# A change to a kernel

A Trainium2 kernel in Tile. Each change is traced through the code before it is run; then its result is given, and at the end why.

## The inputs

From the reference program:

~~~python
D_MODEL = 1024
BATCH = 1
SEQ = 512
DEPTH = 1
N_MEM = 256
GDN_HEADS = 8
GDN_DK = 128
GDN_DV = 128
GDN_KW = GDN_HEADS * GDN_DK
GDN_VW = GDN_HEADS * GDN_DV
SHORT_CONV = 4
CHUNK = 64
CONV_CH = D_MODEL
CONV_WIDTH = 31
XATTN_HEADS = 4
XATTN_HD = D_MODEL // XATTN_HEADS
D_FF = 2816
QKV_W = 2 * GDN_KW + GDN_VW
IN_SIZES = (QKV_W, GDN_VW, GDN_HEADS, GDN_HEADS, 2 * CONV_CH, 2 * D_MODEL)
IN_WIDTH = QKV_W + GDN_VW + 2 * GDN_HEADS + 2 * CONV_CH + 2 * D_MODEL
DN_ALPHA = (2 * DEPTH) ** 0.25
DN_BETA = (8 * DEPTH) ** -0.25
LN_EPS = 1e-5
RMS_EPS = 1e-6
_first_inputs = first_inputs
_narrow_inputs = first_inputs
HEAD_DIM = 64
RET_HEADS = 8
NSA_HEADS = 8
NSA_KV_HEADS = 2
NSA_GROUP = NSA_HEADS // NSA_KV_HEADS
D_RET = RET_HEADS * HEAD_DIM
D_NSA = NSA_HEADS * HEAD_DIM
D_MIX = D_RET + D_NSA
D_KV = NSA_KV_HEADS * HEAD_DIM
N_BRANCH = 3
RET_CHUNK = 128
ROPE_THETA = 10000.0
CMP_BLOCK = 32
CMP_STRIDE = 16
CMP_HIDDEN = 256
SLC_BLOCK = 64
SLC_TOPK = 16
EPS = 1e-6
def setup_inputs(seed=0):
    out = dict(first_inputs(seed))
    for name, value in second_inputs(seed + 1).items():
        if name != "x":
            out[name + "_2"] = value
    for name, value in third_inputs(seed + 2).items():
        if name != "x":
            out[name + "_3"] = value
    return out
def setup_inputs(seed=0):
    import zlib
    import numpy as np
    out = dict(_drawn_inputs(seed))
    spreads = {}
    factors = {'b_gate_3': 8.0}
    for name, (base, spread) in spreads.items():
        noise = np.random.default_rng([zlib.crc32(name.encode()), seed]).standard_normal(out[name].shape)
        drawn = base * np.exp(spread * noise) if base else spread * noise
        out[name] = __import__('jax').numpy.asarray(drawn.astype(out[name].dtype))
    for name, factor in factors.items():
        out[name] = (out[name] * factor).astype(out[name].dtype)
    return out
~~~

## The kernel

This version passes the check below. Parts that the changes do not touch are left out, as marked.

~~~python
# ... lines 1 to 6 stand in the diff
from concourse import mybir
from concourse._compat import with_exitstack
FT = mybir.dt.float32
FR = mybir.dt.float32r
AF = mybir.ActivationFunctionType
OP = mybir.AluOpType
AX = mybir.AxisListType
PSUM = bass.MemoryType.PSUM
DRAM = bass.MemoryType.DRAM
T = 512
D = 1024
FF = 2816
ALPHA = 2.0 ** 0.25
LN_EPS = 1e-5
# ... lines 21 to 28 stand in the diff
def shape_constants():
    f32 = np.float32
    p = np.arange(128)[:, None]
    j = np.arange(128)[None, :]
# ... lines 33 to 37 left out
    for i, b in enumerate((16, 32)):
        m[4 + i] = (p // (2 * b) == j // (2 * b)) & ((p // b) % 2 == 1) & ((j // b) % 2 == 0)
    m[6] = np.where(j <= p, 0.0, NEG)
    squares = np.ascontiguousarray(m.transpose(1, 0, 2))
# ... lines 42 to 44 left out
    decay = np.where(diff >= 0, np.exp(log_g[:, None, None] * np.maximum(diff, 0)), 0.0) * 0.125
    decay = decay.astype(f32)
# ... lines 47 to 71 left out
    return {
        "k_squares": squares, "k_decay": decay, "k_rope": np.ascontiguousarray(rope.astype(f32)),
# ... lines 74 to 76 left out
class Act:
    def __init__(self, make, per=2):
        self.make, self.per, self.tiles = make, per, {}
    def pair(self, i):
        if i not in self.tiles:
            self.tiles[i] = (self.make(), self.make())
        return self.tiles[i]
    def hi(self, k):
        return self.pair(k // self.per)[0][:, k % self.per]
    def lo(self, k):
        return self.pair(k // self.per)[1][:, k % self.per]
@with_exitstack
# ... lines 89 to 94 stand in the diff
        return f"{x}{n_names[0]}"
    cpool = ctx.enter_context(tc.tile_pool(name="cpool", bufs=1))
    ypool = ctx.enter_context(tc.tile_pool(name="ypool", bufs=6))
    dpool = ctx.enter_context(tc.tile_pool(name="dpool", bufs=1, space=DRAM))
    rpool = ctx.enter_context(tc.tile_pool(name="rpool", bufs=1))
    wpool = ctx.enter_context(tc.tile_pool(name="wpool", bufs=1, side="right"))
    xpool = ctx.enter_context(tc.tile_pool(name="xpool", bufs=4, side="right"))
    now = {"lo": V, "dq": S, ("sb", "wr"): (rpool, 2), ("sb", "wh"): (wpool, 4), ("sb", "wl"): (wpool, 4)}
    class room:
        def __init__(self, upper=(), **tags):
            self.sides = {"left": tags, "right": dict(upper)}
        def __enter__(self):
            self.stack = ExitStack()
            self.before = {t: now.get(("sb", t)) for tags in self.sides.values() for t in tags}
            for side, tags in self.sides.items():
                if tags:
                    pool = self.stack.enter_context(tc.tile_pool(name=nm("sb"), bufs=1, side=side, reuse_waits="tile"))
                    now.update({("sb", t): (pool, n) for t, n in tags.items()})
# ... lines 113 to 120 left out
        at = 0
# ... lines 122 to 125 left out
    def work(tag, shape, dt=FT):
        pool, n = now["sb", tag]
        return pool.tile(list(shape), dt, tag=tag, name=nm(tag), bufs=n)
    def slot(dt=FR, shape=(128, 2, T), tag="m"):
        return work(tag, shape, dt)
    def xslot():
        return xpool.tile([128, 4, T], FR, tag="x", name=nm("x"))
    def t2(shape=(128, T), dt=FT):
        return work("t2", shape, dt)
    def t1(shape=(128, 128), dt=FT):
        return ypool.tile(list(shape), dt, tag="t1", name=nm("t1"))
    def tiny(shape, tag="tiny"):
        return ypool.tile(list(shape), FT, tag=tag, name=nm(tag), bufs=24 if tag == "tiny" else 6)
    def bank(shape=(128, T), tag="pj"):
        turn = turns[tag]
        i = turn[0] + turn[2] % turn[1]
        turn[2] += 1
# ... lines 143 to 169 stand in the diff
                pass
    def seq(*gens):
        for g in gens:
            yield from g
    def interleave(*weighted):
        live = [[g, w, 0.0] for g, w in weighted]
        while live:
            it = min(live, key=lambda e: e[2] / e[1])
            before = pe_ns[0]
            try:
                next(it[0])
            except StopIteration:
                live.remove(it)
# ... lines 183 to 214 stand in the diff
    V.memset(nhalf, -0.5)
    cols = {}
    def columns(rows):
        r = t1()
        V.memset(r, 0.0)
        at = 0
        for key, src in rows:
            n, w = src.shape
            S.dma_start(r[at:at + n, :w], src)
            cols[key] = at
            at += n
        p = tbank((128, T))
        PE.transpose(p[:, :128], r, ident)
        c = cpool.tile([128, 128], FT, name=nm("cols"))
        A.copy(c, p[:, :128])
        for key, src in rows:
            cols[key] = c[:, cols[key]:cols[key] + src.shape[0]]
# ... lines 232 to 236 left out
        S.dma_start(t, bass.AP(tensor=ap.tensor, offset=ap.offset, ap=[[0, 128], [1, n]]))
# ... lines 238 to 241 left out
        S.dma_start(t, bass.AP(tensor=ap.tensor, offset=ap.offset, ap=[[0, 128], [1, D]]))
        return t
    def dram_w(name):
        ap = a[name]
        return ap.rearrange("o r c -> (o r) c") if len(ap.shape) == 3 else ap
    def split(src, hi, lo, eng=None):
        A.copy(hi, src)
        (eng or V).tensor_sub(lo, src, hi.bitcast(FT))
    def wload(src, k0, kn, c0, cn, eng=None):
        n = kn * cn
        raw, hi, lo = work("wr", (128, 1024)), work("wh", (128, 1024), FR), work("wl", (128, 1024), FR)
        rv, hv, lv = (t[:, :n].rearrange("p (k c) -> p k c", k=kn) for t in (raw, hi, lo))
        now["dq"].dma_start(rv, src[k0 * 128:(k0 + kn) * 128, c0:c0 + cn].rearrange("(k p) c -> p k c", p=128))
        split(raw[:, :n], hi[:, :n], lo[:, :n], eng or now["lo"])
        return hv, lv
# ... lines 257 to 264 left out
    def inv_sqrt(o, x, scale, eps, n):
        V.tensor_scalar(o, x, scale, eps, OP.mult, OP.add)
        G.tensor_tensor(o, o, nhalf[:, :n], OP.pow)
# ... lines 268 to 277 left out
    def feature_proj(src, c0, nf, act, nk, consume, tag="pj", group=2):
        f = 0
        while f < nf:
            n = min(group, nf - f)
            ps = [bank(tag=tag) for _ in range(n)]
            step = 8 // n if nk > 8 // n else nk
# ... lines 284 to 299 left out
        for src, c0, banks in jobs:
# ... lines 301 to 314 left out
    def token_proj(src, c0, cn, act, nk, consume, tail=0, start=0, fine=False):
        per = max(1, min(nk, 1024 // cn))
        chunks = [(k0, min(per, nk - k0)) for k0 in range(0, nk, per)]
        chunks = chunks[start // per:] + chunks[:start // per]
        last = (start or nk) - 1
        held = []
        ps = {} if tail >= len(chunks) else {tt: bank() for tt in range(4)}
# ... lines 322 to 344 left out
    x_dram, acts = {}, {}
    def residual(rows, tag="m"):
# ... lines 347 to 352 left out
    def block_out(act, nk, src, ys, alpha, norm, key, dest=None, tail=3, start=0, tag="m"):
# ... lines 354 to 356 left out
        acts[key] = new
        sts = []
        def first(tt, p):
            yh = ys[tt][:, :512]
            V.scalar_tensor_tensor(yh, yh, alpha, p, OP.mult, OP.add)
            if norm is not None:
                sts.append(tiny((128, 2, 6), "st"))
                V.bn_stats(sts[tt][:, 0], yh)
        def second(tt, p):
# ... lines 366 to 368 left out
            rows = None
            if dest is not None:
                rows = dest[tt * 128:(tt + 1) * 128]
            else:
                rows = dpool.tile([128, D], FT, name=nm("xd"))
                x_dram.setdefault(key, []).append(rows)
            plain = dest is None and key != "b1_4"
            def done(i):
# ... lines 377 to 396 left out
        yield from token_proj(src, 0, 512, act, nk, first, start=start)
        yield from token_proj(src, 512, 512, act, nk, second, tail=tail)
# ... lines 399 to 401 left out
        A.activation(z, y, AF.Square, accum_out=ss)
# ... lines 403 to 408 left out
    def swiglu(act, wg, gc, wu, uc, scale, h, f0, f1, first=None):
# ... lines 410 to 437 left out
    def ffn(act, wg, gc, wu, uc, wd, scale, res, norm, key, dest=None):
# ... lines 439 to 442 left out
        src = dram_w(wd)
        def part(c0):
            def consume(tt, p):
                y = ys[tt][:, c0:c0 + 512]
                V.scalar_tensor_tensor(y, y, ALPHA, p, OP.mult, OP.add)
            return consume
        for c0 in (0, 512):
# ... lines 450 to 465 left out
    def setup_columns():
# ... lines 467 to 471 left out
        taps = a["conv_dw_w"].rearrange("o j (c p) -> (o j c) p", p=128)
        for i in range(2):
            columns([(f"taps{i}", taps[i * 124:(i + 1) * 124])])
        q4 = a["gdn_conv_qkv"].rearrange("o j (c p) -> (o j c) p", p=128)
        columns([("q4", q4)])
        r = t2((128, 4, 2, 64))
        for i, n in enumerate(("q_norm_w_2", "k_norm_slc_2", "k_norm_win_2", "k_norm_cmp_2")):
            ap = a[n]
            S.dma_start(r[0:1, i], bass.AP(tensor=ap.tensor, offset=ap.offset, ap=[[64, 1], [0, 2], [1, 64]]))
        p = tbank((128, T))
        for i in range(4):
            PE.transpose(p[:, i:i + 1], r[0:1, i].rearrange("p a d -> p (a d)"), ident[0:1, 0:1])
        c = cpool.tile([128, 4], FT, name="c4")
        A.copy(c, p[:, :4])
        V.tensor_scalar(c[:, 0:1], c[:, 0:1], 0.125, None, OP.mult)
        for i, key in enumerate(("qn2", "ksn", "kwn", "kcn2")):
            cols[key] = c[:, i:i + 1]
        yield
    def tap31(j, c):
# ... lines 491 to 524 stand in the diff
            y = slot(FT, (128, D), "ma")
            st = tiny((128, 2, 6))
            ps = []
            for kk in range(2):
                p = tbank()
                for j in range(4):
                    c = 4 * kk + j
                    PE.transpose(p[:, j], cv["out"][c // 2][:, c % 2, tt * 128:(tt + 1) * 128], ident)
                A.copy(y[:, kk * 512:(kk + 1) * 512].rearrange("p (j d) -> p j d", j=4), p)
                V.bn_stats(st[:, kk], y[:, kk * 512:(kk + 1) * 512])
            mv = tiny((128, 2))
            V.bn_aggr(mv, st)
            r = tiny((128, 1))
            inv_sqrt(r, mv[:, 1:2], 1.0, LN_EPS, 1)
            V.tensor_scalar(y, y, mv[:, 0:1], r, OP.subtract, OP.mult)
            ys.append(y)
            yield
        cv["rows"] = ys
# ... lines 543 to 555 left out
    gd = {}
    def gdn_gates():
# ... lines 558 to 570 left out
        def sm(i):
# ... lines 572 to 600 left out
        gd["rows"] = dpool.tile([32, 128], FT, name="gcrow")
        S.dma_start(gd["rows"], row[:32])
        V.tensor_tensor(small[:, 3], pc[:, 32:64], small[:, 5], OP.subtract)
# ... lines 604 to 608 left out
        gd.update(rq=sm(6), beta=sm(0), ngc=sm(7), egc=sm(1), negc=sm(2), kd=sm(3), egl=sm(4))
        yield
    def four(x, h):
        return x[:, :, h:h + 1].to_broadcast([128, 4, 128])
    def gdn_start():
        ps = {i: bank() for i in (1, 0, 2)}
        gd["pre", 0] = ps
        yield from by_halves([(dram_w("w_in"), i * 1024, [ps[i]]) for i in (1, 0, 2)], acts["b1_1"])
# ... lines 617 to 630 stand in the diff
                turn(p[:, c], x[:, c], ident)
            return p
# ... lines 633 to 671 stand in the diff
                return cols["q4"][:, c:c + 1]
# ... lines 673 to 702 stand in the diff
            for c in range(2):
                ch = 2 * cc + c
                mm(p[:, c], kq[:, ch, 0], kq[:, ch])
            for c in range(2):
                ch = 2 * cc + c
# ... lines 708 to 751 stand in the diff
        def b4(m):
            return m[:, None, :].to_broadcast([128, 4, 128])
        for n in (16, 32, 64):
            pairs = [(slice(0, 128), slice(0, 128))]
            if n > 16:
                pairs = [(slice(i, i + n), slice(i + n, i + 2 * n)) for i in range(0, 128, 2 * n)]
                q = slice(0, pairs[-1][0].stop)
                p = bank(tag="gt", shape=(128, 4, 128))
# ... lines 760 to 766 stand in the diff
                    mm(p[r, c, q], mt[q, c, r], X[q, c, q])
            if n == 16:
                V.tensor_tensor(X, p, b4(lev[:, 0]), OP.mult)
# ... lines 770 to 776 stand in the diff
                    mm(p[q, c, r], X[r, c, q], Y[r, c, r])
            if n == 16:
                V.tensor_tensor(Y, Y, p, OP.subtract)
# ... lines 780 to 786 stand in the diff
            r = t1()
            if c:
                p = bank(tag="gt", shape=(128, 4, 128))
                mm(p[:, 0], kq[:, c, 0], Sx)
                mm(p[:, 1], kq[:, c, 1], Sx)
                V.scalar_tensor_tensor(r, p[:, 0], gd["negc"][:, c, h:h + 1], v[:, c], OP.mult, OP.add)
# ... lines 793 to 804 stand in the diff
            mm(p[:, 0], at[:, c], vn)
            if c < 3:
                Sn = t1()
                if c:
                    V.scalar_tensor_tensor(Sn, Sx, gd["egl"][:, c, h:h + 1], p[:, 1], OP.mult, OP.add)
                else:
                    A.copy(Sn, p[:, 1])
                Sx = Sn
            if c:
# ... lines 814 to 831 stand in the diff
            turn(p[:, c], o[:, c], ident)
        if h // 2 not in gd:
# ... lines 834 to 853 stand in the diff
        gd[key] = tiles
        def consume(f, p):
            if f % 2 == 0:
                tiles.append(slot(FT, tag=tag))
            b = 0.0 if bias is None else bias[:, f:f + 1]
            A.activation(tiles[f // 2][:, f % 2], p, AF.Sigmoid, bias=b)
        yield from feature_proj(w, c0, 8, act, 8, consume, bt, group)
# ... lines 861 to 867 left out
    def gated(key, w, act, nk, bias, tag="pj"):
        w = dram_w(w)
# ... lines 870 to 882 left out
        acts[ykey] = act
# ... lines 884 to 924 left out
        ps = [bank(tag=tag), bank(tag=tag)]
# ... lines 926 to 937 left out
    def soft(ps, P_, gate=None):
        m = tiny((128, 1))
        V.reduce_max(m, ps, axis=AX.X, negate=True)
        s_ = tiny((128, 1))
        A.activation(P_, ps, AF.Exp, bias=m, scale=1.0, accum_out=s_)
# ... lines 943 to 947 left out
    def cross_queries():
# ... lines 949 to 951 left out
        def consume(f, p):
            A.activation(qt.hi(f), p, AF.Copy, scale=1.0 / 16)
            V.scalar_tensor_tensor(qt.lo(f), p, 1.0 / 16, qt.hi(f).bitcast(FT), OP.mult, OP.subtract)
        ps = [bank() for _ in range(3)]
# ... lines 956 to 959 left out
    def cross_attention():
# ... lines 961 to 964 left out
        def unit(h, tt):
# ... lines 966 to 991 left out
        yield from staggered([unit(h, tt) for h in range(4) for tt in range(4)])
# ... lines 993 to 996 left out
        s_ = work(n2["sq"], (128, 8, 64))
# ... lines 998 to 1007 left out
        A.activation(hi, p, AF.Copy, scale=col)
        V.scalar_tensor_tensor(lo, p, col, hi.bitcast(FT), OP.mult, OP.subtract)
    def nsa_keys():
# ... lines 1011 to 1014 left out
        def consume(tt, p):
# ... lines 1016 to 1031 left out
    def nsa_queries():
# ... lines 1033 to 1036 left out
        def consume(tt, p):
            ts_ = slice(tt * 128, (tt + 1) * 128)
            pv = p.rearrange("p (h d) -> p h d", h=8)
            r = head_rms(pv, 8)
            q = work("o", (128, 8, 64))
            V.tensor_tensor(q, pv, r[:, :, None].to_broadcast([128, 8, 64]), OP.mult)
            pt = tbank()
            for j in range(4):
                PE.transpose(pt[:, j], q[:, 2 * j:2 * j + 2].rearrange("p u d -> p (u d)"), ident)
            qs = n2["q"].rearrange("p (j u) t -> p j u t", u=2)
            for u in range(2):
                ps, os_ = slice(u * 64, u * 64 + 64), slice(64 - u * 64, 128 - u * 64)
                A.activation(qs[ps, :, u, ts_], pt[ps], AF.Copy, scale=col[ps])
                V.scalar_tensor_tensor(qs[os_, :, u, ts_], pt[ps], col[ps], qs[ps, :, u, ts_].bitcast(FT),
                                       OP.mult, OP.subtract)
# ... lines 1052 to 1059 left out
        s_ = work(n2["sq"], (128, T))
# ... lines 1061 to 1071 left out
    def compress():
        w = dram_w("w_in_2")
        act = acts["b1_4"]
        for i, nmx in enumerate(("k", "v")):
# ... lines 1076 to 1084 left out
            def consume(f, p):
                for g in range(2):
                    for par in range(2):
                        ps_ = slice(par * 64, (par + 1) * 64)
                        src = p[g * 64:(g + 1) * 64, par:par + 1]
                        view = bass.AP(tensor=src.tensor, offset=src.offset,
                                       ap=[list(src.ap[0]), [2, 16], [16, 31]])
                        V.tensor_tensor(ff[ps_, :, g * 32:g * 32 + 31], view,
                                        pos[ps_, :, None].to_broadcast([64, 16, 31]), OP.add)
# ... lines 1094 to 1140 left out
    def nsa_attention():
# ... lines 1142 to 1261 left out
        units = []
# ... lines 1263 to 1268 left out
    def staggered(units):
        live, units = [], list(units)
# ... lines 1271 to 1280 left out
    def overlapped(units, depth):
        live = []
        units = list(units)
# ... lines 1284 to 1293 left out
    def ret_qk(key, c0):
# ... lines 1295 to 1297 left out
        def consume(tt, p):
# ... lines 1299 to 1312 left out
        yield from token_proj(w, c0, 512, act, 8, consume, tail=4, fine=True)
    def ret_v():
        w = dram_w("w_in_2")
        n2["rv"] = [slot(FT, tag="r") for _ in range(2)]
        def consume(tt, p):
            A.copy(n2["rv"][tt // 2][:, tt % 2], p)
        yield from token_proj(w, W2["rv"], 512, acts["b1_4"], 8, consume, tail=4, fine=True)
    def silu_proj(key, c0, tag, group=2):
        w = dram_w("w_in_2")
        tiles = []
        n2[key], n2[key, "done"] = tiles, 0
        def consume(f, p):
            n2[key, "done"] = f + 1
            if f % 2 == 0:
                tiles.append(slot(FT, tag=tag))
            A.activation(tiles[f // 2][:, f % 2], p, AF.Silu)
# ... lines 1329 to 1355 left out
    def ret_out(j):
# ... lines 1357 to 1359 left out
        of = work("of", (128, T))
# ... lines 1361 to 1366 left out
        on = work("of", (128, 8, 64))
# ... lines 1368 to 1380 left out
    def na_q():
        qs = n3["q"] = work("nq", (128, 8, T), FR)
        def consume(f, p):
            for u in range(2):
                ps, os_ = slice(u * 64, u * 64 + 64), slice(64 - u * 64, 128 - u * 64)
                for w in range(4):
                    src = p[ps].rearrange("p (r w c) -> p w r c", r=8, w=4)[:, w]
                    hi, lo = (qs[x, 2 * f + u, w * 128:(w + 1) * 128].rearrange("p (r c) -> p r c", r=8)
                              for x in (ps, os_))
                    A.activation(hi, src, AF.Copy, scale=0.125)
                    V.scalar_tensor_tensor(lo, src, 0.125, hi.bitcast(FT), OP.mult, OP.subtract)
        yield from feature_proj(dram_w("w_in_3"), 0, 4, acts["b2"], 8, consume)
    def na_k():
        kh, kl = work("nkh", (128, 8, T), FR), work("nkl", (128, 4, T), FR)
        n3["k"] = kh, kl
        def consume(f, p):
            for u in range(2):
                ps, os_ = slice(u * 64, u * 64 + 64), slice(64 - u * 64, 128 - u * 64)
                A.copy(kh[ps, 2 * f + u], p[ps])
                V.tensor_sub(kl[ps, f], p[ps], kh[ps, 2 * f + u].bitcast(FT))
                A.copy(kh[os_, 2 * f + u], p[ps])
        yield from feature_proj(dram_w("w_in_3"), 512, 4, acts["b2"], 8, consume)
    def na_v():
        v = n3["v"] = work("nv", (128, 4, 2, T))
        def consume(f, p):
            vf = work("vf", (128, 4, 8, 32))
            for w in range(4):
                src = p.rearrange("p (r c) -> p r c", r=8)[:, :, NA_FROM[w]:NA_FROM[w] + 32]
                if w % 2:
                    A.copy(vf[:, w], src)
                else:
                    V.tensor_copy(vf[:, w], src)
            for wp in range(2):
                pt = bank((128, 2, 2, 128), "tp")
                for w in range(2):
                    for c in range(2):
                        PE.transpose(pt[:, w, c], vf[:, 2 * wp + w, 4 * c:4 * c + 4].rearrange("p r c -> p (r c)"), ident)
                A.copy(v[:, 2 * wp:2 * wp + 2, :, f * 128:(f + 1) * 128], pt)
        yield from feature_proj(dram_w("w_in_3"), 1024, 4, acts["b2"], 8, consume)
    NA_STEP, NA_ROW, NA_HEAD = 528, 16 * 527, 8 * 16 * 527
    def rpb_tables():
        rows = dpool.tile([120, 64], FT, name="rpbrows")
# ... lines 1423 to 1427 left out
        src, dst = rows[0:1, 0:1], scr[0:1]
# ... lines 1429 to 1436 left out
        s_ = tiny((128, 2), "fsm")
# ... lines 1438 to 1461 left out
    def na_attention():
# ... lines 1463 to 1466 left out
        def opened(j):
            for hp in range(2):
                h = 2 * j + hp
                tab = work("tab", (128, 3, 8, 32))
                src = n3["scr"][0:1]
                for kind in range(3):
                    S.dma_start(tab[:, kind], bass.AP(tensor=src.tensor, offset=src.offset + h * NA_HEAD + 15 + 8 * kind,
                                                      ap=[[NA_STEP - 1, 128], [64, 8], [1, 32]]))
                    G.tensor_tensor(tab[:, kind], tab[:, kind], win[:, kind, None, :].to_broadcast([128, 8, 32]), OP.add)
                tabs[h] = tab
            yield
        def unit(j, w):
# ... lines 1479 to 1509 left out
        units = []
# ... lines 1511 to 1515 left out
    def mla_latents():
# ... lines 1517 to 1525 left out
        def consume(tt, p):
# ... lines 1527 to 1552 left out
        s_ = work("rp", (128, 8, 2, 2, 8))
# ... lines 1554 to 1621 left out
    with ffn_room():
# ... lines 1623 to 1628 left out
        first = ffn(acts["x"], "ffn1_wg", 0, "ffn1_wu", 0, "ffn1_wd", 0.5, x_dram["x"], ("ln1_g", "ln1_b"), "b1_1",
                    out if upto == 1 else None)
        for _ in range(4):
# ... lines 1632 to 1634 left out
        S.dma_start(cneg, a["k_squares"][:, 6])
        run(first)
    if upto == 1:
        return
    with ExitStack() as outer:
        outer.enter_context(room(dict(ma=12)))
        mark("gdn")
        with room(vk=6, mt=4, at=4, Y=4, X=2, pad=2, xr=3, sq=1, t2=4, sqc=1, gsmall=1, ub=1, yb=1, tb=1):
            sq, lev = work("xr", (128, 3, 128)), work("sqc", (128, 2, 128))
            S.dma_start(sq, a["k_squares"][:, 1:4])
            for i, j in enumerate((2, 4)):
                S.dma_start(lev[:, i], a["k_squares"][:, j])
            triu, ones, gneg, lev = sq[:, 0], sq[:, 2], lev[:, 0], lev[:, 1:2]
            zero = work("sq", (128, 4, 128))
            V.memset(zero, 0.0)
            for t in ("sm", "sy", "sx"):
                gd[t] = dpool.tile([64, BLOCK_STEP], FT, name=t)
            for t in ("sy", "sx"):
# ... lines 1653 to 1674 stand in the diff
            run(gate_proj("gcx", "w_in", 7184, acts["b1_1"], None, "mf"))
            run(split_o())
            run(interleave((gated("ga", "w_gdn_out", gd["oact"], 8, None), 1.0), (seq(conv_norm(), conv_act()), 0.5)))
            run(merge("y1", "ga", "gcx", "w_conv_out", cv["act"], 8, cols["bco"], "ma"))
            mark("mixout")
            run(block_out(acts["y1"], 8, dram_w("w_mix_out"), residual(x_dram["b1_1"], "mf"), ALPHA, ("ln2_g", "ln2_b"),
# ... lines 1681 to 1684 left out
    with room(dict(m=20), mf=6, t2=8):
        run(mem_rows(), cross_queries(), mem_k())
        banks(po=2, sc=2, tp=2, pj=2)
        run(mem_v(0))
        run(interleave((cross_attention(), 1.0), (mem_v(1), 1.5)))
        wide()
        mark("xo")
        run(block_out(acts["xo"], 8, dram_w("w_xo"), residual(x_dram["b1_2"], "mf"), ALPHA, ("ln3_g", "ln3_b"), "b1_3",
# ... lines 1693 to 1798 left out
~~~

## The check

Each version is built for the chip and then run in the instruction-level simulator with its race detector on. The run must end, and the outputs must be finite and agree with the reference within bounds. A version can fail by a data race, a semaphore race, a deadlock, NaN or inf, wrong values, a read of memory that it has not written, or a refusal by the build. The simulator fills memory that was never written with NaN and refuses most reads of bytes that still belong to an earlier tile. Tile gives a tile its slot at its first write; tiles of one tag take their slots in the order in which the code first writes them, while other ready work may be reordered; a deadlock over slots is found when the kernel is built.

## Change 1, to the kernel above

~~~diff
--- before.py
+++ after.py
@@ -1,6 +1,5 @@
 import math
 from contextlib import ExitStack
-from itertools import islice
 import numpy as np
 import concourse.bass as bass
 import concourse.tile as tile
@@ -21,8 +20,6 @@
 RMS_EPS = 1e-6
 NEG = -1e30
 MARKS = None
-CONV_LATER = 300
-BLOCKS_LATER = 100
 BLOCK_STEP = 16 * 128 + 16
 NA_FROM = (0, 8, 24, 32)
 NA_KIND = (2, 1, 1, 0)
@@ -89,6 +86,7 @@
 def kernel_body(ctx: ExitStack, tc: tile.TileContext, a: dict, out: bass.AP, upto=99):
     nc = tc.nc
     V, A, G, PE, S = nc.vector, nc.scalar, nc.gpsimd, nc.tensor, nc.sync
+    pe_ns, dve_ns = [0.0], [0.0]
     n_names = [0]
     def nm(x):
         n_names[0] += 1
@@ -143,27 +141,29 @@
         return pspool.tile(list(shape), FT, tag=f"bank{i}", name=nm("mm"), bufs=1)
     def tbank(shape=(128, 4, 128)):
         return bank(shape, "tp")
-    pe_ns = [0.0]
-    order = {"on": False, "last": None}
-    def placed(inst):
-        if order["on"]:
-            if order["last"] is not None:
-                tc.add_manual_dep(inst.ins, order["last"].name, mybir.DependencyInfo(
+    last = {}
+    def keep_order(start):
+        for inst in nc.cur_bb.bb.instructions[start:]:
+            if inst.engine == mybir.EngineType.SP:
+                continue
+            if inst.engine in last:
+                tc.add_manual_dep(inst, last[inst.engine].name, mybir.DependencyInfo(
                     mybir.DependencyClass.NoSync, mybir.DependencyReason.DATA), reason="order of emission")
-            order["last"] = inst.ins
-    def in_order(on):
-        order.update(on=on, last=None)
+            last[inst.engine] = inst
+            if inst.engine == mybir.EngineType.DVE:
+                n = math.prod(k for _, k in inst.outs[0].ap[1:])
+                dve_ns[0] = max(dve_ns[0], pe_ns[0]) + 180.0 + 1.1 * n
     def mm(o, lhsT, rhs, start=True, stop=True):
-        pe_ns[0] += 230.0
-        placed(PE.matmul(o, lhsT, rhs, start=start, stop=stop))
+        pe_ns[0] += 230.0 if rhs.shape[-1] <= 128 else 450.0
+        PE.matmul(o, lhsT, rhs, start=start, stop=stop)
     def mm3(o, lh, rh, start, stop):
         pe_ns[0] += 680.0
-        placed(PE.matmul(o, lh[1], rh[0], start=start, stop=False))
-        placed(PE.matmul(o, lh[0], rh[1], start=False, stop=False))
-        placed(PE.matmul(o, lh[0], rh[0], start=False, stop=stop))
+        PE.matmul(o, lh[1], rh[0], start=start, stop=False)
+        PE.matmul(o, lh[0], rh[1], start=False, stop=False)
+        PE.matmul(o, lh[0], rh[0], start=False, stop=stop)
     def turn(o, x, i):
         pe_ns[0] += 110.0
-        placed(PE.transpose(o, x, i))
+        PE.transpose(o, x, i)
     def run(*gens):
         for g in gens:
             for _ in g:
@@ -183,32 +183,55 @@
                 continue
             it[2] += pe_ns[0] - before + 50.0
             yield
-    later = []
-    def after(ns, work_):
-        later.append((pe_ns[0] + ns, work_))
-    def due(all_=False):
-        for i, (t, work_) in enumerate(later):
-            if all_ or t <= pe_ns[0]:
-                del later[i]
-                work_()
-                return True
+    procs, units, loaded, behind, background = [], [], [], [], [[], []]
+    def spawn(g, ns=0.0):
+        procs.append([pe_ns[0] + ns, g])
+    def split_ahead(n):
+        for u in ([u for u in units if u["may"]()] + units)[:n]:
+            if u["w"] is None and sum(e["w"] is not None for e in units) < 3:
+                u["w"] = wload(*u["src"])
+    def fill_dve():
+        while dve_ns[0] < pe_ns[0]:
+            todo = background[0] or background[1]
+            if not todo:
+                break
+            start = len(nc.cur_bb.bb.instructions)
+            todo.pop(0)()
+            keep_order(start)
+    def step():
+        due = [p for p in procs if p[0] <= pe_ns[0]]
+        if due:
+            p = min(due, key=lambda e: e[0])
+            ns = next(p[1], None)
+            if ns is None:
+                procs.remove(p)
+            else:
+                p[0] = pe_ns[0] + ns
+            return True
+        if not behind:
+            u = next((u for u in units if u["may"]()), None)
+            if u is not None:
+                units.remove(u)
+                if u["w"] is None:
+                    u["w"] = wload(*u["src"])
+                behind.append(u["body"](*u["w"]))
+                split_ahead(2)
+        if behind:
+            if next(behind[0], None) is None:
+                behind.pop()
+            return True
+        if procs:
+            pe_ns[0] = min(p[0] for p in procs)
+            return True
+        if background[0] or background[1]:
+            pe_ns[0] += 1000.0
+            return True
         return False
-    def phase(chain, filler, share):
-        filler, credit = iter(filler), 0.0
-        def fill():
-            before = pe_ns[0]
-            if not due() and next(filler, None) is None:
-                return None
-            return pe_ns[0] - before + 20.0
-        for _ in chain:
-            credit += share
-            while credit > 0:
-                took = fill()
-                if took is None:
-                    break
-                credit -= took
-        while fill() is not None:
-            pass
+    def unit(src, body, may=lambda: True):
+        units.append({"src": src, "body": body, "may": may, "w": None})
+    def until(flag):
+        while not flag():
+            yield 500.0
     ident = cpool.tile([128, 128], FT, name="ident")
     S.dma_start(ident, a["k_squares"][:, 0])
     nhalf = cpool.tile([128, 8], FT, name="nhalf")
@@ -491,34 +514,49 @@
         i = j * 8 + c
         return cols[f"taps{i // 124}"][:, i % 124:i % 124 + 1]
     cv = {}
-    def glu_conv(c0, c1):
+    def glu_conv(c):
         w = dram_w("w_in")
         act = acts["b1_1"]
-        for c in range(c0, c1):
+        ps = []
+        def taps(pad, o):
+            s_ = []
+            def first():
+                s_.append(bank(tag="cv"))
+                A.activation(s_[0], pad[:, 0:T], AF.Identity, bias=cols["convb"][:, c:c + 1], scale=tap31(0, c))
+            def tap(j):
+                V.scalar_tensor_tensor(s_[0] if j < 30 else o, pad[:, j:j + T], tap31(j, c), s_[0], OP.mult, OP.add)
+                if j == 30:
+                    cv["open"] -= 1
+            background[1].append(first)
+            background[1].extend([lambda j=j: tap(j) for j in range(1, 31)])
+        def consume():
             if c % 2 == 0:
                 cv.setdefault("out", []).append(slot(FT, tag="ma"))
-            ps = []
-            for base in (4112, 4112 + 1024):
-                p = bank()
-                h, l = wload(w, 0, 8, base + c * 128, 128)
-                for k in range(8):
-                    mm3(p, (h[:, k], l[:, k]), (act.hi(k), act.lo(k)), k == 0, k == 7)
-                    if k % 2:
-                        yield 1
-                ps.append(p)
             pad = work("pad", (128, T + 30))
-            V.memset(pad[:, :30], 0.0)
+            G.memset(pad[:, :30], 0.0)
             A.copy(pad[:, 30:], ps[0])
             sg = work("xr", (128, T))
             A.activation(sg, ps[1], AF.Sigmoid)
+            yield 1500.0
             G.tensor_tensor(pad[:, 30:], pad[:, 30:], sg, OP.mult)
-            o = cv["out"][c // 2][:, c % 2]
-            with tc.high_priority(-CONV_LATER):
-                s_ = bank(tag="cv")
-                A.activation(s_, pad[:, 0:T], AF.Identity, bias=cols["convb"][:, c:c + 1], scale=tap31(0, c))
-                for j in range(1, 31):
-                    V.scalar_tensor_tensor(s_ if j < 30 else o, pad[:, j:j + T], tap31(j, c), s_, OP.mult, OP.add)
-            yield 1
+            yield 1500.0
+            taps(pad, cv["out"][c // 2][:, c % 2])
+        def body(h, l):
+            p = bank()
+            for k in range(8):
+                mm3(p, (h[:, k], l[:, k]), (act.hi(k), act.lo(k)), k == 0, k == 7)
+                if k % 2:
+                    yield 1
+            ps.append(p)
+            if len(ps) == 2:
+                spawn(consume())
+        def may():
+            return cv.get("open", 0) < 2
+        def opened(h, l):
+            cv["open"] = cv.get("open", 0) + 1
+            yield from body(h, l)
+        unit((w, 0, 8, 4112 + c * 128, 128), opened, may)
+        unit((w, 0, 8, 4112 + 1024 + c * 128, 128), body, lambda: bool(ps))
     def conv_norm():
         ys = []
         for tt in range(4):
@@ -617,14 +655,17 @@
     def gdn_rows(h):
         w = dram_w("w_in")
         act = acts["b1_1"]
-        kq = slot(FT, (128, 4, 2, 128), "ma")
-        vk = slot(FT, (128, 2, 4, 128), "vk")
-        v, kdec = vk[:, 0], vk[:, 1]
-        left = [3]
+        tiles, left = [], [3]
+        def made():
+            if not tiles:
+                kq = slot(FT, (128, 4, 2, 128), "ma")
+                vk = slot(FT, (128, 2, 4, 128), "vk")
+                tiles.extend((kq, vk[:, 0], vk[:, 1]))
+            return tiles
         def ready():
             left[0] -= 1
             if not left[0]:
-                gd["rows", h] = kq, v, kdec
+                gd["rows", h] = tuple(tiles)
         def four_turned(x):
             p = tbank()
             for c in range(4):
@@ -633,39 +674,8 @@
         def squares(r, x):
             for c in range(4):
                 A.activation(t1(), x[:, c], AF.Square, accum_out=r[:, c:c + 1])
-        def of_v(x):
-            A.copy(v, four_turned(x))
-            ready()
-        def of_q(x):
-            r = tiny((128, 4))
-            squares(r, four_turned(x))
-            rq = gd["rq"][:, :, h]
-            V.tensor_scalar(rq, r, 128.0, 128.0 * RMS_EPS, OP.mult, OP.add)
-            G.tensor_tensor(rq, rq, nhalf[:, :4], OP.pow)
-            ready()
-        def of_k(x):
-            p = four_turned(x)
-            s_ = work("sq", (128, 4, 128))
-            A.copy(s_, p)
-            r = tiny((128, 4))
-            squares(r, s_)
-            inv_sqrt(r, r, 1.0, RMS_EPS, 4)
-            G.tensor_tensor(s_, s_, r[:, :, None].to_broadcast([128, 4, 128]), OP.mult)
-            def back():
-                A.copy(kq[:, :, 0], four_turned(s_))
-                G.tensor_tensor(kdec, s_, four(gd["kd"], h), OP.mult)
-                ready()
-            after(8000.0, back)
-        for i, then in ((1, of_k), (0, of_q), (2, of_v)):
-            if ("pre", h) in gd:
-                p = gd["pre", h][i]
-            else:
-                hw, lw = wload(w, 0, 8, i * 1024 + h * 128, 128)
-                p = bank()
-                for k in range(8):
-                    mm3(p, (hw[:, k], lw[:, k]), (act.hi(k), act.lo(k)), k == 0, k == 7)
-                    if k % 2:
-                        yield 1
+        def post(i, p):
+            kq, v, kdec = made()
             x = work("xr", (128, T))
             def tap(j):
                 c = j * 24 + i * 8 + h
@@ -673,30 +683,67 @@
             A.activation(x, p, AF.Copy, scale=tap(3))
             for d in range(1, 4):
                 V.scalar_tensor_tensor(x[:, d:], p[:, :T - d], tap(3 - d), x[:, d:], OP.mult, OP.add)
+            yield 4000.0
             xf = x.rearrange("p (c t) -> p c t", c=4)
             if i == 0:
                 A.activation(kq[:, :, 1], xf, AF.Silu)
                 xf = kq[:, :, 1]
             else:
                 A.activation(x, x, AF.Silu)
-            after(8000.0, lambda then=then, xf=xf: then(xf))
-            yield 1
+            yield 2500.0
+            q = four_turned(xf)
+            if i == 2:
+                A.copy(v, q)
+            elif i == 0:
+                r = tiny((128, 4))
+                squares(r, q)
+                yield 1500.0
+                rq = gd["rq"][:, :, h]
+                V.tensor_scalar(rq, r, 128.0, 128.0 * RMS_EPS, OP.mult, OP.add)
+                G.tensor_tensor(rq, rq, nhalf[:, :4], OP.pow)
+            else:
+                s_ = work("sq", (128, 4, 128))
+                A.copy(s_, q)
+                r = tiny((128, 4))
+                squares(r, s_)
+                yield 2000.0
+                inv_sqrt(r, r, 1.0, RMS_EPS, 4)
+                G.tensor_tensor(s_, s_, r[:, :, None].to_broadcast([128, 4, 128]), OP.mult)
+                yield 3500.0
+                A.copy(kq[:, :, 0], four_turned(s_))
+                G.tensor_tensor(kdec, s_, four(gd["kd"], h), OP.mult)
+            ready()
+        def body(i):
+            def project(hw, lw):
+                p = bank()
+                for k in range(8):
+                    mm3(p, (hw[:, k], lw[:, k]), (act.hi(k), act.lo(k)), k == 0, k == 7)
+                    if k % 2:
+                        yield 1
+                spawn(post(i, p))
+            return project
+        def may():
+            return h < 6 or ("done", h // 2 * 2 - 6) in gd
+        for i in (1, 0, 2):
+            if ("pre", h) in gd:
+                spawn(post(i, gd["pre", h][i]))
+            else:
+                unit((w, 0, 8, i * 1024 + h * 128, 128), body(i), may)
     def chunks(t, i):
         src = t[0:1, 0:1]
         return bass.AP(tensor=src.tensor, offset=src.offset + i * 32 * BLOCK_STEP,
                        ap=[[128, 128], [8 * BLOCK_STEP, 4], [1, 128]])
     def gdn_decay(h):
-        while ("rows", h) not in gd:
-            yield 1
         kq, v, kdec = gd["rows", h]
         dt_ = t2((128, 4, 128))
         src = gd["rows"][0:1, 0:1]
-        S.dma_start(dt_, bass.AP(tensor=src.tensor, offset=src.offset + h * 128, ap=[[0, 128], [1024, 4], [1, 128]]))
+        A.dma_start(dt_, bass.AP(tensor=src.tensor, offset=src.offset + h * 128, ap=[[0, 128], [1024, 4], [1, 128]]))
+        yield 4000.0
         G.tensor_tensor(dt_, dt_, gneg[:, None, :].to_broadcast([128, 4, 128]), OP.add)
+        yield 2500.0
         for c in range(4):
             A.activation(dt_[:, c], dt_[:, c], AF.Exp, bias=gd["ngc"][:, c, h:h + 1], scale=1.0)
-        yield 1
-        yield 1
+        yield 3000.0
         mt, at = work("mt", (128, 4, 128)), work("at", (128, 4, 128))
         for cc in range(2):
             p = bank(tag="gt", shape=(128, 2, 2, 128))
@@ -708,44 +755,50 @@
                 V.scalar_tensor_tensor(mt[:, ch], p[:, c, 0], gd["beta"][:, ch, h:h + 1], dt_[:, ch],
                                        OP.mult, OP.mult)
             V.tensor_tensor(at[:, 2 * cc:2 * cc + 2], p[:, :, 1], dt_[:, 2 * cc:2 * cc + 2], OP.mult)
-            yield 1
-        S.dma_start(chunks(gd["sm"], h % 2), mt)
+            yield 1500.0
+        A.dma_start(chunks(gd["sm"], h % 2), mt)
         gd["decay", h] = [mt, at]
-        yield 1
     def gdn_blocks(h):
         def blocks(t):
             src = t[0:1, 0:1]
             return bass.AP(tensor=src.tensor, offset=src.offset, ap=[[BLOCK_STEP, 64], [128, 16], [1, 16]])
         ub, yb, tb = work("ub", (64, 16, 16)), work("yb", (64, 16, 16)), work("tb", (64, 64))
-        S.dma_start(ub, blocks(gd["sm"]))
-        with tc.high_priority(-BLOCKS_LATER):
-            V.memset(yb, 0.0)
-            V.memset(yb.rearrange("p a b -> p (a b)")[:, ::17], 1.0)
-            for k in range(15, 0, -1):
-                t = tb[:, :k * (16 - k)].rearrange("p (i j) -> p i j", i=k)
-                V.tensor_tensor(t, ub[:, 0:k, k:k + 1].to_broadcast([64, k, 16 - k]),
-                                yb[:, k:k + 1, k:16].to_broadcast([64, k, 16 - k]), OP.mult)
-                V.tensor_tensor(yb[:, 0:k, k:16], yb[:, 0:k, k:16], t, OP.subtract)
-        S.dma_start(blocks(gd["sy"]), yb)
+        yield 3500.0
+        A.dma_start(ub, blocks(gd["sm"]))
+        G.memset(yb, 0.0)
+        G.memset(yb.rearrange("p a b -> p (a b)")[:, ::17], 1.0)
+        yield 4000.0
+        def column(k):
+            t = tb[:, :k * (16 - k)].rearrange("p (i j) -> p i j", i=k)
+            V.tensor_tensor(t, ub[:, 0:k, k:k + 1].to_broadcast([64, k, 16 - k]),
+                            yb[:, k:k + 1, k:16].to_broadcast([64, k, 16 - k]), OP.mult)
+            V.tensor_tensor(yb[:, 0:k, k:16], yb[:, 0:k, k:16], t, OP.subtract)
+        background[0].extend([lambda k=k: column(k) for k in range(15, 0, -1)])
+        yield from until(lambda: not background[0])
+        yield 1000.0
+        A.dma_start(blocks(gd["sy"]), yb)
         A.copy(ub, yb.rearrange("p a b -> p b a"))
-        S.dma_start(blocks(gd["sx"]), ub)
+        yield 1000.0
+        A.dma_start(blocks(gd["sx"]), ub)
+        yield 3500.0
+        yield from until(lambda: h == 0 or (("merged", h - 2) in gd and ("merged", h - 1) in gd))
         for t, s_ in (("Y", "sy"), ("X", "sx")):
             for i in range(2):
                 m = work(t, (128, 4, 128))
-                S.dma_start(m, chunks(gd[s_], i))
+                A.dma_start(m, chunks(gd[s_], i))
                 gd["decay", h + i].append(m)
-        yield 1
-    def gdn_ahead(h):
-        yield from interleave((gdn_decay(h), 1.0), (gdn_decay(h + 1), 1.0))
+        yield 4000.0
+    def gdn_pair(h):
+        yield from until(lambda: ("rows", h) in gd and ("rows", h + 1) in gd)
+        spawn(gdn_decay(h))
+        spawn(gdn_decay(h + 1), 700.0)
+        yield from until(lambda: ("decay", h) in gd and ("decay", h + 1) in gd)
         yield from gdn_blocks(h)
-    def gdn_heads(h, ahead):
-        live = [gdn_head(h), gdn_head(h + 1)]
-        while live:
-            live = [g for g in live if next(g, None) is not None]
-            next(ahead, None)
-            yield 1
-        for _ in ahead:
-            yield 1
+        yield from until(lambda: h == 0 or (("done", h - 2) in gd and ("done", h - 1) in gd))
+        spawn(gdn_head(h))
+        spawn(gdn_head(h + 1), 1000.0)
+        if h < 6:
+            spawn(gdn_pair(h + 2))
     def gdn_head(h):
         kq, v, kdec = gd["rows", h]
         mt, at, Y, X = gd["decay", h]
@@ -760,7 +813,7 @@
                 for c in range(4):
                     turn(p[q, c, q], Y[q, c, q], ident[q, q])
                 A.copy(X[q, :, q], p[q, :, q])
-                yield 1
+                yield 2000.0
             p = bank(tag="gt", shape=(128, 4, 128))
             for c in range(4):
                 for q, r in pairs:
@@ -770,7 +823,7 @@
             else:
                 for q, r in pairs:
                     A.copy(X[r, :, q], p[r, :, q])
-            yield 1
+            yield 2000.0
             p = bank(tag="gt", shape=(128, 4, 128))
             for c in range(4):
                 for q, r in pairs:
@@ -780,7 +833,8 @@
             else:
                 for q, r in pairs:
                     A.mul(Y[q, :, r], p[q, :, r], -1.0)
-            yield 1
+            yield 2000.0
+        gd["merged", h] = True
         o = t2((128, 4, 128))
         Sx = None
         for c in range(4):
@@ -793,12 +847,12 @@
                 A.activation(o[:, c], p[:, 1], AF.Copy, scale=gd["egc"][:, c, h:h + 1])
             else:
                 r = v[:, 0]
-            yield 1
+            yield 2000.0
             p = bank(tag="gt", shape=(128, 4, 128))
             mm(p[:, 0], Y[:, c], r)
             vn = t1()
             A.activation(vn, p[:, 0], AF.Copy, scale=gd["beta"][:, c, h:h + 1])
-            yield 1
+            yield 2000.0
             p = bank(tag="gt", shape=(128, 4, 128))
             if c < 3:
                 mm(p[:, 1], kdec[:, c], vn)
@@ -814,18 +868,21 @@
                 V.tensor_tensor(o[:, c], o[:, c], p[:, 0], OP.add)
             else:
                 A.copy(o[:, 0], p[:, 0])
-            yield 1
+            yield 2000.0
+        gd["late", h] = True
         r = tiny((128, 4))
         for c in range(4):
             A.activation(t1(), o[:, c], AF.Square, accum_out=r[:, c:c + 1])
+        yield 2000.0
         rq = gd["rq"][:, :, h]
         V.tensor_mul(r, r, rq)
         V.tensor_mul(r, r, rq)
         inv_sqrt(r, r, 1.0 / 128, RMS_EPS, 4)
+        yield 2000.0
         V.tensor_mul(r, r, rq)
         G.tensor_tensor(o, o, r[:, :, None].to_broadcast([128, 4, 128]), OP.mult)
-        while ("z", h) not in gd:
-            yield 1
+        yield 2500.0
+        yield from until(lambda: ("z", h) in gd)
         z = gd["z", h]
         p = bank(tag="gt", shape=(128, 4, 128))
         for c in range(4):
@@ -834,20 +891,32 @@
             gd[h // 2] = slot(FT, tag="ma")
         V.scalar_tensor_tensor(gd[h // 2][:, h % 2], p.rearrange("p a b -> p (a b)"), cols["gng"], z,
                                OP.mult, OP.mult)
-        yield 1
+        gd["done", h] = True
     def gdn_z(h):
-        w = dram_w("w_in")
         act = acts["b1_1"]
-        hw, lw = wload(w, 0, 8, 3072 + h * 128, 128)
-        p = bank()
-        for k in range(8):
-            mm3(p, (hw[:, k], lw[:, k]), (act.hi(k), act.lo(k)), k == 0, k == 7)
-            if k % 2:
-                yield 1
-        z = t2()
-        A.activation(z, p, AF.Silu)
-        gd["z", h] = z
-        yield 1
+        def body(hw, lw):
+            p = bank()
+            for k in range(8):
+                mm3(p, (hw[:, k], lw[:, k]), (act.hi(k), act.lo(k)), k == 0, k == 7)
+                if k % 2:
+                    yield 1
+            z = t2()
+            A.activation(z, p, AF.Silu)
+            gd["z", h] = z
+        unit((dram_w("w_in"), 0, 8, 3072 + h * 128, 128), body, lambda: ("merged", h) in gd)
+    def gdn_gate(f):
+        act = acts["b1_1"]
+        def body(hw, lw):
+            p = bank()
+            for k in range(8):
+                mm3(p, (hw[:, k], lw[:, k]), (act.hi(k), act.lo(k)), k == 0, k == 7)
+                if k % 2:
+                    yield 1
+            if f % 2 == 0:
+                gd.setdefault("ga", []).append(slot(FT, tag="ma"))
+            A.activation(gd["ga"][f // 2][:, f % 2], p, AF.Sigmoid)
+        unit((dram_w("w_in"), 0, 8, 6160 + f * 128, 128), body,
+             lambda: ("done", 3) in gd and (f < 2 or ("merged", 7) in gd and f < 6 or ("done", 7) in gd))
     def gate_proj(key, wname, c0, act, bias, tag="m", bt="pj", group=2):
         w = dram_w(wname)
         tiles = []
@@ -1653,22 +1722,22 @@
                 for i in range(2):
                     S.dma_start(chunks(gd[t], i), zero)
             now["lo"] = G
-            run(gdn_start(), gdn_gates(), gdn_rows(0))
-            while due(True):
-                pass
+            run(gdn_start(), gdn_gates())
             banks(pj=3, tp=1, gt=3, cv=1)
-            now["dq"] = A
-            in_order(True)
-            ga = gate_proj("ga", "w_in", 6160, acts["b1_1"], None, "ma")
-            phase((), seq(glu_conv(0, 1), gdn_rows(1), glu_conv(1, 2)), 0.0)
-            phase(gdn_ahead(0), seq(gdn_rows(2), gdn_rows(3), glu_conv(2, 3)), 1500.0)
-            phase(gdn_heads(0, gdn_ahead(2)), seq(gdn_rows(4), gdn_rows(5), glu_conv(3, 4), gdn_z(0), gdn_z(1)), 2600.0)
-            phase(gdn_heads(2, gdn_ahead(4)), seq(gdn_rows(6), gdn_rows(7), glu_conv(4, 5), gdn_z(2), gdn_z(3)), 2600.0)
-            phase(gdn_heads(4, gdn_ahead(6)), seq(glu_conv(5, 7), gdn_z(4), gdn_z(5), islice(ga, 9)), 2000.0)
-            phase(gdn_heads(6, iter(())), seq(glu_conv(7, 8), gdn_z(6), gdn_z(7), islice(ga, 9)), 1500.0)
-            in_order(False)
-            run(ga)
-            now.update(lo=V, dq=S)
+            gdn_rows(0)
+            spawn(gdn_pair(0))
+            for what in (glu_conv, 0), (gdn_rows, 1), (glu_conv, 1), (gdn_rows, 2), (gdn_rows, 3), (glu_conv, 2), \
+                    (gdn_rows, 4), (gdn_rows, 5), (gdn_z, 0), (gdn_z, 1), (glu_conv, 3), (gdn_rows, 6), (gdn_rows, 7), \
+                    (gdn_z, 2), (gdn_z, 3), (glu_conv, 4), (glu_conv, 5), (gdn_z, 4), (gdn_z, 5), (glu_conv, 6), \
+                    (gdn_z, 6), (gdn_z, 7), (glu_conv, 7), *[(gdn_gate, f) for f in range(8)]:
+                what[0](what[1])
+            while True:
+                fill_dve()
+                start = len(nc.cur_bb.bb.instructions)
+                if not step():
+                    break
+                keep_order(start)
+            now["lo"] = V
         wide()
         mark("mix2")
         with room(dict(m=10), mf=6, t2=5):
~~~

### Trace

1. Hunks in diff order.
 - `islice`, `CONV_LATER` and `BLOCKS_LATER` go. `pe_ns` moves up and `dve_ns` is new.
 - `placed`/`in_order` become `keep_order(start)`, which chains every non-SP instruction of the loop per engine.
 - `after`/`due`/`phase` become `spawn`, `split_ahead`, `fill_dve`, `step`, `unit` and `until`.
 - `glu_conv(c)` becomes two units, with taps in `background[1]`; tags `pad`, `xr`, `ma`, banks `pj`, `cv`.
 - `gdn_rows` becomes `post` processes; tags `xr`, `sq`, `ma`, `vk`, bank `tp`.
 - `gdn_decay`, `gdn_blocks` and `gdn_pair` use ACT-issued DMAs; tags `t2`, `mt`, `at`, `ub`, `yb`, `tb`, `Y`, `X`, and DRAM `sm`, `sy`, `sx`.
 - `gdn_head` gets timed yields. `gdn_z` and `gdn_gate` become units. The driver is a `while True` loop.

2. Ordering as a source of cycles. Each engine except SP now runs in emission order, and a data edge always points to an earlier emission. A cycle needs a tile whose slot is freed only by an instruction emitted later. Each tag is therefore checked for live tiles at each first write.

3. `wh`, `wl` (4) and `wr` (2). `split_ahead` loads only while `sum(e["w"] is not None for e in units) < 3`, and `behind` holds one more unit: 3 + 1 = 4. If three stalled units are loaded and a fourth unit `may` run, its own `wload` is the fourth tile, since the previous unit's matmuls are all emitted. `wr` dies inside `split`. The count fits exactly.

4. The pre banks. `gdn_rows(0)` now comes after `banks(pj=3, tp=1, gt=3, cv=1)`, so could a new bank name overlay a pending `gd["pre", 0]`? The three posts are spawned at the current `pe_ns`, so they are due first. Each emits its `A.activation(x, p, ...)` and three `V.scalar_tensor_tensor` before `yield 4000.0`. All reads of the pre banks are emitted before any new bank is written.

5. `xr` (3) and `sq` (1). The three posts of head 0 take three `x` tiles at once. The next `xr` write is `sg`, after two glu units of 8 × 680 = 5440 each, about 10.9 us. The posts let `x` go at 4.0 or 6.5 us and due processes run first, so they are free by then. Later posts come 5.4 us apart, two or three live. `s_` lives about 5.5 us per head and k posts are at least 16 us apart.

6. `vk` (6). Rows 0 to 5 fill it. Rows 6 need `("done", 0)`. Rows 7 test the same flag: `h // 2 * 2 - 6` is 0 for h = 7, although the eighth tile needs head 1 gone. In the list `(gdn_z, 1)` precedes rows 6, and three row-6 projections (16 us) separate `done 0` from the first post of rows 7, while head 1 trails head 0 by about one z unit. The tile is free.

7. `X` (2) and `Y` (4). `gdn_blocks(h)` loads only after `("merged", h - 2)` and `("merged", h - 1)`. After `gd["merged", h] = True` the head reads `Y` only, so X slots are free. Y holds pairs h-2 and h, because heads h-2 start only after heads h-4 are done. `mt` and `at` follow the same rule, as `gdn_pair(h + 2)` is spawned with the heads of h.

8. `t2` (4). Two `dt_`, two `o` and two `z` compete. A `dt_` written by ACT while both `o` and both `z` are live would hang, because freeing `o` needs later ACT work. `gdn_pair(h + 2)` starts after pair h - 2 is done, and its rows come earlier in the list than `z(h)`. For h = 0 the rows of 3 end near 88 us, while `o` is first written after eight merge yields of at least 2 us, past 100 us. So `dt_` comes first and dies before `z`. For pairs 4 and 6 the rows precede the previous z units, so `dt_` starts at once.

9. `ma` (12). At the gates f = 2..5 the flag is `("merged", 7)`: cv out 4, kq of heads 6 and 7, `gd` 0..2, `ga` 0..2, a total of 12. The thirteenth tile is `gd[3]`, written by head 6 after its last kq matmul is emitted, so kq 6 is free. The last gate tile waits for `("done", 7)`. The final set is 4 + 4 + 4.

10. `t1` (6). Two heads hold Sx twice and one r or vn each, 4 tiles; Sn makes 5. A `squares` tile is only written, so a sixth suffices from a free pool.

11. Convolution. `may` keeps `open < 2`, and tap 30 lowers it, so a third `pad` is written only after an old pad's last read is emitted. `cv` has one bank and `background[1]` is a queue, so `first` of the next channel follows tap 30 of the one before. Every tap reads one PSUM operand and one SBUF operand.

12. The glu halves on `pj`. `bank` rotates three banks, and the first half's bank is read only in `consume`, after the second half. If two other units ran between, the second half would land on the held bank and hang. The second half is the first eligible unit unless earlier list entries turn eligible meanwhile. For glu 1 to 6 the earlier entries are rows or z units already eligible when reached. For glu 7, z 6 and z 7 precede it, and one would have to become `merged` within its first half and the other before the z unit that then runs has ended. Its start waits for channel 5's taps, and rough sums put it at about 345 us against a merge near 360. A single intervening z is harmless. This is possible, not shown.

13. Blocks. `G.memset(yb, 0.0)` and the strided memset write SBUF, legal for GpSimd. Columns run k = 15 down to 1 in `background[0]`, and `until(lambda: not background[0])` holds `A.dma_start(blocks(gd["sy"]), yb)` until all are emitted. `sm` is rewritten by decay h + 2 only after blocks h ended. DRAM tiles carry tracked dependencies.

14. Values. `made()` gives kq, v, kdec; `ready()` counts three. `gd["ga"]` replaces the old `gate_proj` list with column 6160 + f·128 and the same Sigmoid. `gd["rq"]` is written before `ready()` in the q post. z uses 3072 + h·128. The arithmetic is unchanged.

15. End of loop. `step` returns False only without due work, eligible units, processes or background. `until` keeps processes alive until heads 6 and 7 are done, and then the last gates become eligible. Any use of the removed helpers in left-out lines cannot be seen.

16. Weighing. No certain fault was met. The riskiest new access is the held `pj` bank across glu 7's halves; the list order of its second unit and the late `open < 2` gate close it on the estimated times only. Next is the t2 order of step 8, closed by the rows preceding z. The forecast is a pass, with a slot deadlock as the main alternative.

Verdict before the run: it passes the check (chance of passing: 69 in 100).

### Result

The version passed the check.

## Why change 1 passed

A near version deadlocked:

~~~text
DeadlockException: Deadlock detected!
Tile wh757_4621 (needed by I-4624, InstTensorCopy from kernel.py::271) is waiting for a slot of tag 'wh' of pool 'wpool' (bufs=4); all of that tag's slots are held by wh619_3989, wh692_4367, wh741_4545, wh744_4551.
Tile wr831_5021 (needed by I-5024, InstDMACopy from kernel.py::277) is waiting for a slot of tag 'wr' of pool 'rpool' (bufs=2); all of that tag's slots are held by wr756_4620, wr818_4956.
If the tiles on a line above must be live at the same time, raise bufs= for their tag or give some of them another tag.
  line 1864, in kernel: with tile.TileContext(nc) as tc:
~~~

From that version to this one:

~~~diff
--- before.py
+++ after.py
@@ -189,5 +189,5 @@
     def split_ahead(n):
         for u in ([u for u in units if u["may"]()] + units)[:n]:
-            if u["w"] is None:
+            if u["w"] is None and sum(e["w"] is not None for e in units) < 3:
                 u["w"] = wload(*u["src"])
     def fill_dve():
~~~

The place most likely to break is the `wh`/`wl` budget of 4 tiles, because `split_ahead` loads weights for units that may not yet be allowed to run: its list is `[u for u in units if u["may"]()] + units`.

The line that holds it is `if u["w"] is None and sum(e["w"] is not None for e in units) < 3:`. At most three queued units then hold weights, and `behind` holds one more: 3 + 1 = 4. Before its own `wload`, a started unit is taken out of `units`, and the previous body has emitted all its matmuls.

The near version lacks only the `sum(...) < 3` test. Its message shows `wh619_3989`, `wh692_4367`, `wh741_4545` and `wh744_4551` holding all four slots while `wh757_4621` waits. Likely these holders belong to units loaded ahead whose `may` was still false; the message names tiles, not units. `keep_order` fixes each non-SP engine to emission order, so readers emitted later cannot free the slots. The `wr` wait probably follows: `wr756_4620` is, by its id, the raw tile of the blocked copy.

The deciding rule, that a tile waits until a slot of its tag is released, comes from the message. That build gave no program.

On a chip. No chip run of this version is shown, and a pass in the simulator leaves that open.

The trace in hindsight. The forecast was right. Step 3 decided it: three loaded units plus one running is four, with `wr` dying in `split`. The recounts of steps 6, 7, 9 and 10 agree with the code.

Step 12 overreaches: "For glu 1 to 6 the earlier entries are rows or z units already eligible when reached". That holds only for glu 1 and 2, preceded by rows 1 to 3. From glu 3 on, z units (and rows 6 and 7 from glu 4) wait on `merged` or `("done", 0)`, and `next((u for u in units if u["may"]()), None)` skips them until then. Its "345 us" and "near 360", and step 8's 88 and 100, are estimates. The pass settles both doubts for this emission order: neither deadlock occurs in the passing version. Only the last sentence of step 15, on the removed helpers, concerned left-out lines; the rest of it follows from the printed `step` and `until`.

To carry over. When a Tile change loads tiles ahead for queued work under a fixed per-engine order, count the tiles held by all queued work already loaded, whether or not it is yet allowed to start, add the one in use, and compare the sum with the tag's `bufs`.
